# A change to a kernel

A Trainium2 kernel in raw Bass. Each change is traced through the code before it is run; then its result is given, and at the end why.

## The inputs

From the reference program:

~~~python
D_MODEL = 1024
BATCH = 1
SEQ = 512
DEPTH = 2
N_MIXERS = 2
N_HGRN_LAYERS = (DEPTH + 1) // 2
N_ATTN_LAYERS = DEPTH // 2
HGRN_EXPAND = 128
HGRN_HEADS = D_MODEL // HGRN_EXPAND
HGRN_KEY_DIM = HGRN_EXPAND
HGRN_VAL_DIM = D_MODEL // HGRN_HEADS
HGRN_QK_WIDTH = HGRN_HEADS * HGRN_KEY_DIM
HGRN_V_WIDTH = HGRN_HEADS * HGRN_VAL_DIM
HGRN_IN_WIDTH = 2 * HGRN_QK_WIDTH + 2 * HGRN_V_WIDTH
HGRN_CHUNK = 64
ATTN_HEAD_DIM = 128
DILATED_GROUPS = ((128, 1), (512, 4), (2048, 16))
HEADS_PER_GROUP = 4
N_GROUPS = len(DILATED_GROUPS)
ATTN_HEADS = HEADS_PER_GROUP * N_GROUPS
ATTN_WIDTH = ATTN_HEADS * ATTN_HEAD_DIM
ROPE_THETA = 10000.0
D_FF = ((8 * D_MODEL // 3 + 255) // 256) * 256
NORM_EPS = 1e-6
DEPTH_2 = 1
D_RNN = D_MODEL
RG_HEADS = 4
RG_BLOCK = D_RNN // RG_HEADS
RG_C = 8.0
CONV4_WIDTH = 4
D_CONV = D_MODEL
CONV3_WIDTH = 3
D_FF_2 = ((8 * D_MODEL + 3 * 256 - 1) // (3 * 256)) * 256
PLE_DIM = 256
EPS = 1e-6
W_IN = sum(IN_SPLITS)
_drawn_inputs = setup_inputs
def setup_inputs(seed=0):
    out = dict(first_inputs(seed))
    for name, value in second_inputs(seed + 1).items():
        if name != "x":
            out[name + "_2"] = value
    return out
def setup_inputs(seed=0):
    import zlib
    import numpy as np
    out = dict(_drawn_inputs(seed))
    spreads = {}
    factors = {'hgrn_out_norm': 3.08,
     'b_rg_r_2': 61.482,
     'b_rg_i_2': 32.893,
     'g_ple_2': 7.301,
     'norm_ffn': 3.586,
     'attn_w_qkv': 3.229,
     'attn_w_out': 3.226}
    for name, (base, spread) in spreads.items():
        noise = np.random.default_rng([zlib.crc32(name.encode()), seed]).standard_normal(out[name].shape)
        drawn = base * np.exp(spread * noise) if base else spread * noise
        out[name] = __import__('jax').numpy.asarray(drawn.astype(out[name].dtype))
    for name, factor in factors.items():
        out[name] = (out[name] * factor).astype(out[name].dtype)
    return out
~~~

## The kernel

This version passes the check below. Parts that the changes do not touch are left out, as marked.

~~~python
from contextlib import ExitStack
import numpy as np
import concourse.bass as bass
from concourse import mybir
F32 = mybir.dt.float32
F32R = mybir.dt.float32r
U8 = mybir.dt.uint8
ALU = mybir.AluOpType
ACT = mybir.ActivationFunctionType
AX_X = mybir.AxisListType.X
P = 128
S = 512
DM = 1024
KC = DM // P
DFF = 2816
FT = DFF // P
TT = S // P
HG = 8
AH = 12
GH = 4
# ... lines 21 to 26 stand in the diff
MASKED = -1e30
RG_C = 8.0
V_NORM = 0
V_LB = V_NORM + 9 * KC
V_HG = V_LB + 3 * KC
V_C4W = V_HG + 1
# ... lines 33 to 38 left out
def panel_plan():
    at, first = 0, {}
# ... lines 41 to 50 left out
def group_plan():
    at, first = 0, {}
    for name, n in (("f", 4), ("q", 4), ("i", 4), ("g", 4), ("hgrn_out", 4),
# ... lines 54 to 57 left out
                    ("up2", FT), ("down2", 4), ("ple", 4), ("gate", 4)):
        first[name] = at
        at += n
    return first
SQ0 = [KC * m for m in range(5)] + [KC * (m + 1) for m in range(5, 8)]
# ... lines 63 to 68 stand in the diff
STEPS = len(LEVELS) + 1
def mixer_order():
    f, q, i, g = PAN["f"], PAN["q"], PAN["i"], PAN["g"]
    order = [f, q, i, i + 1, i + 2, i + 3]
    for k in range(1, PAIRS):
        order += [f + k, q + k, g + k - 1]
    return order + [g + PAIRS - 1]
MIX = mixer_order()
HOUT = len(MIX)
# ... lines 78 to 83 left out
class Chain:
    def __init__(self, eng, sem):
        self.eng, self.sem, self.base, self.k, self.i, self.per = eng, sem, 0, 0, None, 0
    def now(self):
        return self.base + self.k if self.i is None else self.per * self.i + (self.base + self.k)
    def step(self, ins):
        ins.then_inc(self.sem, 1)
        self.k += 1
    def settle(self):
        self.eng.wait_ge(self.sem, self.now())
# ... lines 94 to 105 left out
def build(nc, wall, x_t, p_t, vecs_d, ident_d, cs_d, lmask_d, amask_d, sel_d, out_t):
    with ExitStack() as ctx:
        UNIT = 4 * S
        def sb(name, shape, dt=F32):
            return ctx.enter_context(nc.sbuf_tensor(name, shape, dt))
        def sem(name):
            return ctx.enter_context(nc.semaphore(name))
        h = sb("h", [P, KC, S])
        raw = sb("raw", [P, 2, PANEL])
# ... lines 115 to 121 stand in the diff
        ssq2 = sb("ssq2", [P, S])
# ... lines 123 to 129 stand in the diff
        lb = sb("lb", [P, 6, KC])
        spl = sb("spl", [P, 6, KC])
        lmask = sb("lmask", [P, len(LEVELS) + 1, P], U8)
        amask = sb("amask", [P, 4, P])
        region["sel"] = (nc.sbuf_base + 31) // 32 * 32
        sel = sb("sel", [P, GH, P])
        mst = sb("mst", [P, AH, TT])
# ... lines 137 to 144 left out
        def place(name, where, unit, shape, dt=F32):
            return nc.alloc_sbuf_tensor_at(name, shape, dt, offset=region[where] + int(unit * UNIT))
# ... lines 147 to 155 left out
        key = [place(f"key{e}", "a", 20 + 2 * e, [P, 2 * S]) for e in range(2)]
        decay = [place(f"decay{e}", "a", 24 + 2 * e, [P, 2 * S]) for e in range(2)]
        val = place("val", "a", 28, [P, TT, DM])
        gate = place("gate", "a", 36, [P, 4, S])
        scores_of_pair = [place(f"score_pair{e}", "a", 40 + 2 * e, [P, 2 * S]) for e in range(2)]
# ... lines 161 to 184 left out
        asq = place("asq", "a", 40, [P, 2, S])
        gel = place("gel", "a", 42, [P, 2, S])
# ... lines 187 to 192 stand in the diff
        MS = PB[4]
        def pair(g):
            return PB[2 * (g % 2)], PB[2 * (g % 2) + 1]
        def token_bank(n_th, t):
            return PB[6 + t] if n_th == 0 and t < 2 else PB[(2, 3, 6, 7)[t]] if n_th == 2 else PB[t]
# ... lines 198 to 211 left out
        dve_chain = sem("dve_chain")
        masks_ready = sem("masks_ready")
# ... lines 214 to 219 stand in the diff
        rstd_ready = sem("rstd_ready")
        gains_joined = sem("gains_joined")
# ... lines 222 to 236 left out
        gate_ready = sem("gate_ready")
# ... lines 238 to 246 left out
        lev_free = sem("lev_free")
# ... lines 248 to 251 left out
        ket_ready = sem("ket_ready")
        kv_done = sem("kv_done")
# ... lines 254 to 259 stand in the diff
        oh_ready = sem("oh_ready")
        rot_ready = sem("rot_ready")
# ... lines 262 to 315 left out
        def vec(first, j):
            return vecs[:, first + j:first + j + 1]
        def vec_i(first, i, step, s):
            return vecs[:, bass.ds(i * step + (first + s), 1)]
        def span_of(l):
            return 1 << (l - 1)
        def decay_at(p, l):
# ... lines 323 to 325 left out
            at = 2 * S - 4 * S // m
            return decay[p % 2][:, at:at + 2 * S // m]
        def halves_of(t, l):
            m = span_of(l)
            b = t.rearrange("p (n c) -> p n c", c=2 * m)
            return b[:, :, 0:m], b[:, :, m:2 * m]
# ... lines 332 to 338 left out
        def level_bank(l):
            return PB[5 + l % 2]
        def ends_of(p, l):
            t = decay_at(p, l).rearrange("p (n two) -> p n two", two=2)
            to = [P, S // span_of(l), span_of(l)]
            return t[:, :, 0:1].to_broadcast(to), t[:, :, 1:2].to_broadcast(to)
        def tail_bank(hd):
            return PB[5] if hd == HG - 1 else PB[7]
        def root_bank(hd):
            return PB[6] if hd == HG - 1 else MS
        def key_bank(hd):
            return PB[hd - 1] if hd >= HG - 2 else tail_bank(hd)
        def root_of(hd):
            return rstd if hd == HG - 1 else rstd2
# ... lines 353 to 399 left out
        def _(sp):
# ... lines 401 to 424 left out
            sp.dma_start(ident[:], ident_d).then_inc(const_loaded, 16)
# ... lines 426 to 438 left out
            sp.dma_start(un[:], p_t.rearrange("(k p) s -> p k s", p=P)).then_inc(p_loaded, 16)
            load_panels(PAN["down2"] + 4, PAN["ple"])
            for p in range(PAN["ple"], PAN["end"]):
                at = PAN["end"] - 1 if p == PAN["ple"] else p - 1
                sp.wait_ge(lo_ready, p - 1)
                sp.dma_start(raw[:, p % 2, :], wall[at]).then_inc(raw_loaded[p % 2], 16)
# ... lines 445 to 454 left out
        def _(pool):
# ... lines 456 to 470 left out
            def lo_piece(p, a, b):
                s = p % 2
                if a == 0:
                    pool.wait_ge(hi_ready, p + 1)
                for k in range(a, b):
                    c = slice(k * S, (k + 1) * S)
                    ins = nc.gpsimd.tensor_tensor(w_lo[:, s, c], raw[:, s, c], w_hi[:, s, c].bitcast(F32), ALU.subtract)
                if b == 4:
                    ins.then_inc(lo_ready, 1)
# ... lines 480 to 488 left out
            def fold_keys(p, l):
                pool.wait_ge(lev_done, 2 * STEPS * p + 2 * l + 2)
                if l > 1:
                    pool.wait_ge(decay_made, (STEPS - 1) * p + l - 1)
                low = halves_of(key[p % 2], l)[0]
                nc.gpsimd.tensor_tensor(low, low, ends_of(p, l)[1], ALU.mult).then_inc(kend_ready, 1)
            nc.gpsimd.memset(ones[:], 1.0).then_inc(consts_ready, 1)
# ... lines 496 to 504 left out
            pool.wait_ge(sum_added, 6)
            lo_piece(1, 0, 4)
            lo_piece(2, 0, 4)
            lo_piece(3, 0, 4)
            decays(0)
            for n in range(4, 6):
# ... lines 511 to 521 stand in the diff
                    lo_piece(8 + 3 * p, 2, 4)
                    fold_keys(p, 5)
                    decays(p + 1)
                    fold_keys(p, 6)
# ... lines 526 to 533 stand in the diff
                pool.wait_ge(rstd_out, t + 1)
                pool.wait_ge(h_ready, KC * 7 + 10)
                for j in range(OUT_SPLIT, KC):
# ... lines 537 to 539 left out
        def _(act):
            ch = Chain(act, act_chain)
            def af(out, in_, func, **k):
                return nc.scalar.activation(out, in_, func, **k)
            def conv(p, i=None, step=2):
# ... lines 545 to 549 left out
                else:
                    act.wait_ge(raw_loaded[s], i * (8 * step) + 16 * (p // 2 + s))
                    act.wait_ge(panel_done, i * step + (p - 1))
                af(w_hi[:, s, :], raw[:, s, :], ACT.Copy).then_inc(hi_ready, 1)
            def squares(m, j):
# ... lines 555 to 557 left out
                for a in range(2 if m == TWIN else 1):
                    n = SQ0[m] + (2 * j + a if m == TWIN else j)
                    if n >= 2:
                        act.wait_ge(sum_added, n - 1)
                    k = {"scale": vec(GAIN[m], j)} if a else {}
                    af(sq[:, n % 2, :], h[:, j, :], ACT.Square, **k).then_inc(sq_ready, 1)
            def gain_of(m, j):
                return vec(GAIN[m] + (KC if m == TWIN else 0), j)
            def upper(m, j):
                if m == 0:
                    if j:
                        act.wait_ge(x_loaded[j // 2], 16)
                else:
                    act.wait_ge(h_ready, KC * (m - 1 if m <= TWIN else m) + j + 1)
# ... lines 572 to 577 stand in the diff
                    ch.link(af(rstd2[:], MS[:], ACT.Ln, bias=eps[:, 0:1], scale=1.0 / DM))
                    af(rstd2[:], rstd2[:], ACT.Exp, scale=-0.5).then_inc(r4_ready, 1)
                    act.wait_ge(t5_ready, 1)
                    ch.link(af(rstd[:], sq[:, 0, :], ACT.Ln, bias=eps[:, 0:1], scale=1.0 / DM))
                    af(rstd[:], rstd[:], ACT.Exp, scale=-0.5).then_inc(r5_ready, 1)
                    return
                ch.step(af(rstd[:], MS[:], ACT.Ln, bias=eps[:, 0:1], scale=1.0 / DM))
# ... lines 585 to 587 left out
                af(rstd[:], rstd[:], ACT.Exp, scale=-0.5).then_inc(rstd_ready, 1)
# ... lines 589 to 596 left out
            def residual(p0, per, m, ahead=False):
                for q in range(4):
# ... lines 599 to 602 left out
                    for j in (2 * q, 2 * q + 1):
                        upper(m, j)
                    if not (ahead and q < 2):
# ... lines 606 to 611 stand in the diff
                    if s == 0:
                        norm_scale(m)
                    act.wait_ge(sgin_ready, FT * f + s + 1)
                    af(sq[:, s, :], sq[:, s, :], ACT.Silu).then_inc(sg_ready, 1)
                with act.Fori(0, FT // 2 - 1) as i:
                    for s in range(2):
                        conv(PAN[f"up{f}"] + s + 4, i)
                        act.wait_ge(sgin_ready, i * 2 + (FT * f + s + 3))
                        af(sq[:, s, :], sq[:, s, :], ACT.Silu).then_inc(sg_ready, 1)
# ... lines 621 to 623 left out
            def first_upper(n):
                a, b = FIRST_CUTS[n], FIRST_CUTS[n + 1]
                act.wait_ge(first_loaded[n], 16)
                af(w_hi[:, 0, a * HALF:b * HALF], raw[:, 0, a * HALF:b * HALF], ACT.Copy).then_inc(first_hi, 1)
# ... lines 628 to 641 left out
            af(lb[:, 0:3, :], lb[:, 0:3, :], ACT.Exp).then_inc(lb_exp, 1)
            af(spl[:, 1, :], spl[:, 1, :], ACT.Exp).then_inc(lam_exp, 1)
# ... lines 644 to 651 left out
            def gates(p):
                act.wait_ge(gin_ready, p + 1)
                t = gate[:, 2 * p % 4:2 * p % 4 + 2, :]
                af(t, t, ACT.Silu).then_inc(gate_ready, 1)
# ... lines 656 to 670 left out
            def keys_by_token(hd):
                act.wait_ge(ket_done, hd + 1)
                if hd:
                    act.wait_ge(kv_done, hd if hd < HG - 1 else hd - 1)
                af(keys_turned(hd), key_bank(hd)[:, 0:3 * P].rearrange("p (c d) -> p c d", d=P), ACT.Copy)\
                    .then_inc(ket_ready, 1)
            def head_squares(hd):
                act.wait_ge(o_done, hd + 1)
# ... lines 679 to 692 stand in the diff
            def tail(hd, step):
                if step == 0:
                    keys_by_token(hd)
                elif step == 2:
                    head_squares(hd)
                elif step == 3:
                    root(hd)
            for p in range(PAIRS):
                if p:
                    conv(7 + 3 * p)
# ... lines 703 to 709 stand in the diff
                        sigmoids(p + 1)
                    if p < PAIRS - 1 and l == 5:
                        conv(9 + 3 * p)
                        queries(p + 1)
            keys_by_token(HG - 2)
            keys_by_token(HG - 1)
# ... lines 716 to 725 left out
            def exps(hd):
                act.wait_ge(max_ready, hd + 1)
                r = 4 * (hd % 2)
                for n in range(TT):
# ... lines 730 to 732 left out
                    if hd < GH and n:
                        ins = af(s_ab[1][:, n, :], s_ab[1][:, n, :], ACT.Exp, bias=cols[:, r + 1, n:n + 1],
                                 scale=ATT_SCALE, accum_out=cols[:, r + 3, n:n + 1])
# ... lines 736 to 742 left out
            def halves(g, t):
                for c in range(2):
                    bank = qk_banks(g, t)[c]
                    act.wait_ge(qk_ready, 4 * g + t)
                    af(rot[0:64, c, :], bank[64:128, :], ACT.Copy)
                    af(rot[64:128, c, :], bank[0:64, :], ACT.Copy).then_inc(rot_ready, 1)
# ... lines 749 to 766 left out
            def weighted_upper(hd):
                act.wait_ge(prod_ready, hd + 1)
                af(ao_hi[:, hd, :], factor_bank(hd)[:], ACT.Copy).then_inc(aohi_ready, 1)
# ... lines 770 to 806 left out
            af(erow[:], erow[:], ACT.Exp, scale=ATT_SCALE).then_inc(row_exp, 1)
# ... lines 808 to 813 left out
            for g in range(3):
                act.wait_ge(fac_made, g + 1)
                af(fac[0:GH, g, :], erow[:, g, :], ACT.Copy).then_inc(fac_upper, 1)
# ... lines 817 to 837 left out
            for t in range(4):
                for c in range(2):
                    j = 2 * t + c
                    act.wait_ge(rx_scaled, j + 1)
                    af(x4[:, j, :], rx_banks(t)[c][:], ACT.Identity, scale=vec(V_C4W + 3 * KC, j),
                       bias=vec(V_C4B, j)).then_inc(rx_tapped, 1)
                if t < 3:
                    conv(PAN["rx"] + t + 3)
                for j in (2 * t, 2 * t + 1):
                    act.wait_ge(x4_made, j + 1)
                    af(x4_hi[:, j, :], x4[:, j, :], ACT.Copy).then_inc(x4_upper, 1)
# ... lines 849 to 852 left out
            for s in range(2):
                for q in range(4):
# ... lines 855 to 858 left out
                    for c in range(2):
# ... lines 860 to 862 left out
                        else:
                            if j >= 2:
                                act.wait_ge(xi_ready, j - 1)
                            af(un[:, c, :], rg_banks(q)[c][:], ACT.Sigmoid, bias=vec(V_BI, j)).then_inc(ig_ready, 1)
# ... lines 867 to 878 left out
            for j in range(KC):
# ... lines 880 to 882 left out
                af(sq[:, s, :], rr[:, j, :], ACT.Tanh, scale=spl[:, 0, j:j + 1]).then_inc(decay_ready, 1)
                af(asq[:, s, :], rr[:, j, :], ACT.Exp, scale=spl[:, 5, j:j + 1]).then_inc(decay_ready, 1)
                af(rr[:, j, :], rr[:, j, :], ACT.Exp, scale=spl[:, 4, j:j + 1]).then_inc(decay_ready, 1)
                conv(PAN["bg"] + j + 2)
                act.wait_ge(bin_ready, j + 1)
                af(un[:, s, :], un[:, s, :], ACT.Tanh, scale=0.5).then_inc(sgc_ready, 1)
# ... lines 889 to 893 left out
            for j in range(KC):
# ... lines 895 to 898 left out
                af(sq[:, s, :], sq[:, s, :], ACT.Gelu_apprx_tanh).then_inc(gel_ready, 1)
                af(un[:, s, :], un[:, s, :], ACT.Tanh, scale=0.5).then_inc(gel_ready, 1)
# ... lines 901 to 903 left out
                af(m_hi[:, j, :], un[:, s, :], ACT.Copy, scale=0.5).then_inc(mhi_ready, 1)
# ... lines 905 to 919 left out
            for q in range(3):
                if q < 2:
                    conv(PAN["gate"] + q + 2)
                for c in range(2):
                    j = 2 * q + c
                    act.wait_ge(pin_ready, j + 1)
                    af(sgate[:, j, :], sgate[:, j, :], ACT.Tanh, scale=0.5).then_inc(sgate_ready, 1)
# ... lines 927 to 929 left out
            def part_gate(t, c):
                act.wait_ge(pin_ready, 6 + 2 * t + c + 1)
                x = sgate[:, 6 + c, tokens(t)]
                af(x, x, ACT.Tanh, scale=0.5).then_inc(sgate_ready, 1)
# ... lines 934 to 939 left out
            def last_factor(t):
                af(sum_bank(t)[:, tokens(t)], rstd[:, tokens(t)], ACT.Exp, scale=-0.5).then_inc(rstd_ready, 1)
            def last_factor_out(t):
                act.wait_ge(rstd_ready, 8 + t)
                af(rstd[:, tokens(t)], rstd[:, tokens(t)], ACT.Exp, scale=-0.5).then_inc(rstd_out, 1)
# ... lines 945 to 963 left out
        def _(dve):
            ch = Chain(dve, dve_chain)
            tt, ts, stt = nc.vector.tensor_tensor, nc.vector.tensor_scalar, nc.vector.scalar_tensor_tensor
            cp = nc.vector.tensor_copy
            def lower(m, j):
                dve.wait_ge(uhi_ready, KC * m + j + 1)
                stt(u_lo[:, j, :], h[:, j, :], vec(GAIN[m] + (KC if m == TWIN else 0), j), u_hi[:, j, :].bitcast(F32),
                    ALU.mult, ALU.subtract).then_inc(u_ready, 1)
            def sums(m, j):
                for a in range(2 if m == TWIN else 1):
# ... lines 974 to 978 left out
                    else:
                        dve.wait_ge(sum_added, n)
                        ins = tt(total[:], total[:], sq[:, n % 2, :], ALU.add)
                    ins.then_inc(sum_added, 1)
            def residual(p0, g0, per, r, m):
                for q in range(4):
# ... lines 985 to 989 left out
                    dve.sem_inc(group_free, 1)
                    for c in range(2):
# ... lines 992 to 997 stand in the diff
                dve.wait_ge(ready, before + 2)
                dve.sem_inc(group_free, 1)
            def ffn(f, r, m):
                dve.wait_ge(rstd_ready, m + 1)
                with dve.Fori(0, FT // 2) as i:
                    ch.enter(i, 4)
                    for s in range(2):
                        g = GRP[f"up{f}"] + s
                        dve.wait_ge(panel_done, i * 2 + (PAN[f"up{f}"] + s + 1))
                        tt(sq[:, s, :], pair(g)[0][:], rstd[:], ALU.mult).then_inc(sgin_ready, 1)
                        tt(un[:, s, :], pair(g)[1][:], rstd[:], ALU.mult).then_inc(group_free, 1)
# ... lines 1009 to 1012 left out
                        tt(act_lo[:, i * 2 + s, :], un[:, s, :], act_hi[:, i * 2 + s, :].bitcast(F32),
                           ALU.subtract).then_inc(act_ready, 1)
                ch.leave(FT // 2)
                if f == 2:
                    dve.wait_ge(p_loaded, 16)
                    ch.link(cp(p_hi[:], un[:]))
                    tt(p_lo[:], un[:], p_hi[:].bitcast(F32), ALU.subtract).then_inc(pf_ready, 1)
# ... lines 1020 to 1036 left out
            tt(twin, vecs[:, GAIN[TWIN]:GAIN[TWIN] + KC], twin, ALU.mult).then_inc(gains_joined, 1)
# ... lines 1038 to 1062 left out
            def keys(p):
# ... lines 1064 to 1066 left out
                ts(key[p % 2][:], forget[:], -1.0, 1.0, ALU.mult, ALU.add).then_inc(key_ready, 1)
# ... lines 1068 to 1072 left out
            def first_decay(p):
                dve.wait_ge(query_ready, p + 1)
                if p > 1:
                    dve.wait_ge(o_done, 2 * p - 2)
# ... lines 1077 to 1084 left out
            def gate_in(p):
                n = at_g(p)
                dve.wait_ge(panel_done, n + 1)
                both_scaled(n, gate[:, 2 * p % 4:2 * p % 4 + 2, :].rearrange("p c s -> p (c s)"), gin_ready, p)
            def take_products(p, a):
                n = 2 * STEPS * p + a
# ... lines 1091 to 1098 stand in the diff
                dve.wait_ge(lev_free, n)
                bank = level_bank(l)[:].rearrange("p (a n c) -> p a n c", a=2 * TT, c=span_of(l))
                nc.vector.copy_predicated(later_half(scores_of_pair[p % 2][:], l), level_mask(l), bank)\
                    .then_inc(lev_free, 2)
            def chunk_states(hd):
                bank, to = tail_bank(hd), states_of(hd)
# ... lines 1105 to 1107 left out
                if hd:
                    dve.wait_ge(o_done, hd if hd < HG - 1 else hd - 1)
                ch.link(cp(to[:, 0, :], bank[:, 0:P]))
                for c in range(1, 3):
                    ins = stt(to[:, c, :], to[:, c - 1, :], ends[:, c:c + 1], bank[:, c * P:(c + 1) * P],
                              ALU.mult, ALU.add)
# ... lines 1114 to 1126 stand in the diff
                tt(o_lo[:, hd, :], out, o_hi[:, hd, :].bitcast(F32), ALU.subtract).then_inc(oh_ready, 1)
# ... lines 1128 to 1135 stand in the diff
            keys(0)
            first_decay(0)
# ... lines 1138 to 1147 left out
            ch.link(stt(spl[:, 0, :], spl[:, 3, :], 2.0, spl[:, 0, :], ALU.mult, ALU.add))
            ch.link(ts(spl[:, 0, :], spl[:, 0, :], RG_C, None, ALU.mult))
            ts(spl[:, 4, :], spl[:, 0, :], -1.0, None, ALU.mult)
# ... lines 1151 to 1172 stand in the diff
                        elif l == 3:
                            forgets(p + 1)
                        elif l == 5:
                            keys(p + 1)
                            query_in(p + 1)
                        elif l == 7:
# ... lines 1179 to 1191 stand in the diff
                for c in range(2):
                    j = (t // 2) * AH + GH * g + 2 * (t % 2) + c
                    dve.wait_ge(rot_ready, 2 * (4 * g + t) + c + 1)
                    bank = qk_banks(g, t)[c][:]
                    ch.step(tt(bank, bank, cs[:, 0, :], ALU.mult))
# ... lines 1197 to 1206 left out
            def maxima(hd):
# ... lines 1208 to 1210 left out
                bank = score_bank(hd)[:].rearrange("p (n c) -> p n c", c=P)
# ... lines 1212 to 1284 left out
            def weighted(hd):
                dve.wait_ge(fac_done, hd + 1)
                dve.wait_ge(oraw_ready, hd + 1)
                bank = factor_bank(hd)[:]
                tt(bank, o_raw[:, hd, :], bank, ALU.mult).then_inc(prod_ready, 1)
# ... lines 1290 to 1301 left out
            tt(sq[:, 0, :], sq[:, 0, :], PB[5][:], ALU.mult).then_inc(t5_ready, 1)
# ... lines 1303 to 1328 left out
            def x4_lower(t):
                for j in (2 * t, 2 * t + 1):
                    dve.wait_ge(x4_upper, j + 1)
                    tt(x4_lo[:, j, :], x4[:, j, :], x4_hi[:, j, :].bitcast(F32), ALU.subtract).then_inc(x4_ready, 1)
# ... lines 1333 to 1339 left out
            for j in range(KC):
# ... lines 1341 to 1344 left out
                stt(h[:, j, :], h[:, j, :], vec(GAIN[TWIN], j), rstd2[:], ALU.mult, ALU.mult).then_inc(h_ready, 1)
# ... lines 1346 to 1351 left out
            for j in range(KC):
                dve.wait_ge(ig_ready, j + 1)
                tt(x4[:, j, :], x4[:, j, :], un[:, j % 2, :], ALU.mult).then_inc(xi_ready, 1)
# ... lines 1355 to 1361 left out
            for j in range(KC):
                s, g = j % 2, GRP["bg"] + j
                dve.wait_ge(decay_ready, 3 * j + 3)
                stt(m2[:, j, :], asq[:, s, :], 1.0, sq[:, s, :], ALU.add, ALU.mult).then_inc(m2_ready, 1)
                dve.wait_ge(panel_done, PAN["bg"] + j + 1)
                tt(un[:, s, :], pair(g)[1][:], rstd[:], ALU.mult).then_inc(bin_ready, 1)
# ... lines 1368 to 1374 left out
            for j in range(KC):
                s, g = j % 2, GRP["yg"] + j
                dve.wait_ge(panel_done, PAN["yg"] + j + 1)
                tt(sq[:, s, :], pair(g)[0][:], rstd[:], ALU.mult).then_inc(yin_ready, 1)
                tt(un[:, s, :], pair(g)[1][:], rstd[:], ALU.mult).then_inc(yin_ready, 1)
# ... lines 1380 to 1386 left out
                tt(un[:, s, :], un[:, s, :], cc[:, j, :], ALU.add).then_inc(merged_ready, 1)
# ... lines 1388 to 1393 left out
            def gated(j, n, cut):
# ... lines 1395 to 1397 left out
                stt(h[:, j, cut], x, 0.5, h[:, j, cut], ALU.mult, ALU.add).then_inc(h_ready, 1)
            def last_gain(j, n, cut):
                dve.wait_ge(sq_ready, SQ0[7] + n + 1)
                ts(h[:, j, cut], h[:, j, cut], vec(GAIN[7], j), None, ALU.mult).then_inc(gained, 1)
            dve.wait_ge(rstd_ready, 7)
            for q in range(3):
                g = GRP["gate"] + q
                dve.wait_ge(panel_done, PAN["gate"] + q + 1)
# ... lines 1406 to 1408 left out
                if q == 0:
                    dve.wait_ge(group_free, GRP["gate"] + 2)
# ... lines 1411 to 1413 left out
                for j in (2 * q, 2 * q + 1):
                    dve.wait_ge(sq_ready, SQ0[7] + j + 1)
                    if j == 0:
                        ins = cp(ssq[:], sq8[:, j, :])
                    else:
                        dve.wait_ge(sum_added, SQ0[7] + j)
                        ins = tt(ssq[:], ssq[:], sq8[:, j, :], ALU.add)
                    ins.then_inc(sum_added, 1)
# ... lines 1422 to 1451 left out
        def _(pe):
            def mm(out, lhsT, rhs, start=True, stop=True):
                return nc.tensor.matmul(out, lhsT, rhs, start=start, stop=stop, skip_group_check=True)
            def at(c, i, step):
                return c if i is None else i * step + c
            def panel(p, g, x_hi, x_lo, i=None, pstep=2, gstep=2, ks=tuple(range(KC)), first=True, last=True,
# ... lines 1458 to 1461 left out
                pe.wait_ge(hi_ready, at(p + 1, i, pstep))
                if first and free:
                    pe.wait_ge(*free)
                elif first:
                    pe.wait_ge(group_free, at(g + 1, i, gstep))
# ... lines 1467 to 1482 left out
                pe.wait_ge(lo_ready, at(p + 1, i, pstep))
# ... lines 1484 to 1493 left out
            def first_panel():
                w = [t[:, 0, :].rearrange("p (k c) -> p k c", c=HALF) for t in (w_hi, w_lo)]
                pe.wait_ge(group_free, 1)
                for k in range(KC):
                    if k in FIRST_CUTS:
                        pe.wait_ge(first_hi, FIRST_CUTS.index(k) + 1)
# ... lines 1500 to 1528 left out
            def by_tokens(p0, g, n_th, tile_of, beside=None):
                for s in range(2):
# ... lines 1531 to 1534 left out
                    for t in range(TT):
# ... lines 1536 to 1539 left out
                        for n in range(4):
                            k = 4 * s + n
                            for a, (x, v) in enumerate(((u_hi, w[0]), (u_lo, w[0]), (u_hi, w[1]))):
                                ins = mm(token_bank(n_th, t)[:], tile_of(x[:, k, :], t), v[:, n, :], k == 0 and a == 0,
                                         k == KC - 1 and a == 2)
                        if t == TT - 1:
                            ins.then_inc(panel_done, 1)
                        elif s:
                            ins.then_inc(tok_done, 1)
# ... lines 1549 to 1558 stand in the diff
                ins.then_inc(ms_ready, 1)
            def token_columns():
                pe.wait_ge(rstd_ready, 3)
                for k in range(2 * TT):
                    bank, tile_of = ((PB[5], near), (MS, far))[k // TT]
                    ins = nc.tensor.transpose(near(bank, k % TT), tile_of(rstd, k % TT), ident[:])
                ins.then_inc(columns_done, 1)
            def last_sum(t):
                pe.wait_ge(sum_added, SQ0[7] + 6)
                mm(sum_bank(t)[:, tokens(t)], ones[:], ssq[:, tokens(t)], True, False)
                for c in range(2):
                    pe.wait_ge(sq_ready, SQ0[7] + 6 + 2 * t + c + 1)
# ... lines 1571 to 1595 left out
            def near(t, n):
                return t[:, n * P:(n + 1) * P]
            def far(t, n):
                return t[:, n::TT]
            def ffn(f, m):
                project(f"up{f}", FT, u_hi, u_lo, m)
# ... lines 1602 to 1609 stand in the diff
                by_tokens(2 + 2 * t, 2 + 2 * t, t, near)
            def k_step(n, k, x_hi, x_lo):
                w = [t[:, n % 2, :].rearrange("p (k c) -> p k c", c=HALF) for t in (w_hi, w_lo)]
# ... lines 1613 to 1615 left out
                for c in range(2):
                    for a, (v, x) in enumerate(((w[0], x_hi), (w[0], x_lo), (w[1], x_hi))):
                        ins = mm(pair(n)[c][:], v[:, k, c * P:(c + 1) * P], x[:, k, :], k == 0 and a == 0,
                                 k == KC - 1 and a == 2)
                if k == KC - 1:
                    ins.then_inc(panel_done, 1)
# ... lines 1622 to 1627 stand in the diff
                if a == 0 and l == 0:
                    pe.wait_ge(query_ready, p + 1)
                    pe.wait_ge(key_ready, p + 1)
                elif a == 0:
# ... lines 1632 to 1634 left out
                if a == 0:
                    if l == 0 and p or l == 1:
                        pe.wait_ge(lev_free, 2 * STEPS * p + 2 * l)
                    elif l > 2:
# ... lines 1639 to 1648 stand in the diff
                if hd >= HG - 2:
                    pe.wait_ge(lev_free, 2 * STEPS * PAIRS - 2 * (HG - 1 - hd))
                elif hd:
                    pe.wait_ge(on_ready, hd)
                for c in range(TT - 1):
                    ins = nc.tensor.transpose(near(key_bank(hd), c), near(key[hd // 2 % 2], TT * (hd % 2) + c), ident[:])
                ins.then_inc(ket_done, 1)
            def chunk_states(hd):
                pe.wait_ge(ket_ready, hd + 1)
                if hd == HG - 2:
                    pe.wait_ge(on_ready, hd)
# ... lines 1660 to 1662 left out
            def outputs(hd):
                pe.wait_ge(states_ready, hd + 1)
                pe.wait_ge(qdec_ready, STEPS * (hd // 2 + 1))
                pe.wait_ge(lev_free, 2 * STEPS * (hd // 2 + 1))
                bank = tail_bank(hd)
                for c in range(TT):
                    ins = mm(near(bank, c), near(val[:, c, :], hd), near(scores[hd % 4], c), True, c == 0)
                    if c:
                        ins = mm(near(bank, c), states_of(hd)[:, c - 1, :], near(q_dec[hd // 2 % 2], TT * (hd % 2) + c),
# ... lines 1672 to 1681 stand in the diff
                elif step == 1:
                    chunk_states(hd)
                elif step == 2:
# ... lines 1685 to 1744 left out
            def weigh(hd):
                g, c = hd // GH, (hd % GH) * P
                bank = weigh_bank(hd)
# ... lines 1748 to 1760 left out
            def factor(hd):
# ... lines 1762 to 1766 left out
                mm(factor_bank(hd)[:], sel_r[:, hd % GH, :], fac[:, hd // GH, :]).then_inc(fac_done, 1)
# ... lines 1768 to 1943 left out
def _constants():
# ... lines 1945 to 1950 left out
    lmask = np.stack([*lm, a == b], axis=1).astype(np.float32)
# ... lines 1952 to 1956 left out
    return np.eye(P, dtype=np.float32), cs.astype(np.float32), lmask, amask.astype(np.float32), sel
def kernel(**inputs):
# ... lines 1959 to 1961 left out
    ident, cs, lmask, amask, sel = _constants()
# ... lines 1963 to 1974 left out
~~~

## The check

Each version is built for the chip and then run in the instruction-level simulator with its race detector on. The run must end, and the outputs must be finite and agree with the reference within bounds. A version can fail by a data race, a semaphore race, a deadlock, NaN or inf, wrong values, a read of memory that it has not written, or a refusal by the build. The simulator fills memory that was never written with NaN and refuses most reads of bytes that still belong to an earlier tile.

## Change 1, to the kernel above

~~~diff
--- before.py
+++ after.py
@@ -21,6 +21,8 @@
 PLE = 256
 PANEL = 2048
 HALF = PANEL // KC
+LEAST_BLOCK = 16
+CUT = 32
 LEVELS = (64, 32, 16, 8, 4, 2, 1)
 EPS = 1e-6
 ATT_SCALE = 128 ** -0.5
@@ -63,6 +65,9 @@
 GAIN = [V_NORM + KC * m for m in range(5)] + [V_NORM + KC * (m + 1) for m in range(5, 8)]
 TWIN = 4
 OUT_SPLIT = 6
+SPLIT_HEADS = 4
+def splits_before(m):
+    return m - 1 + (m > TWIN)
 PAN = panel_plan()
 GRP = group_plan()
 PAIRS = HG // 2
@@ -115,7 +120,7 @@
         w_hi = sb("w_hi", [P, 2, PANEL], F32R)
         w_lo = sb("w_lo", [P, 2, PANEL], F32R)
         sq = sb("sq", [P, 2, S])
-        region = {"un": (nc.sbuf_base + 31) // 32 * 32}
+        region = {"un": (nc.sbuf_base + 31) // 32 * 32, "sq": (nc.sbuf_base + 31) // 32 * 32 - 2 * UNIT}
         un = sb("un", [P, 2, S])
         ssq = sb("ssq", [P, S])
         region["ssq2"] = (nc.sbuf_base + 31) // 32 * 32
@@ -123,7 +128,8 @@
         rstd2 = sb("rstd2", [P, S])
         rstd = sb("rstd", [P, S])
         rcol = sb("rcol", [P, 2 * TT])
-        ones = sb("ones", [P, P])
+        ones_r = sb("ones_r", [P, P], F32R)
+        ones = ones_r[:].bitcast(F32)
         ident = sb("ident", [P, P])
         vecs = sb("vecs", [P, V_ALL])
         eps = sb("eps", [P, 1])
@@ -187,6 +193,8 @@
         side = place("side", "a", 0, [P, KC, S])
         sgate = place("sgate", "a", 8, [P, KC, S])
         sq8 = place("sq8", "a", 16, [P, KC, S])
+        sum_hi = [place(f"sum_hi{a}", where, 0, [P, S], F32R) for a, where in enumerate(("sq", "un"))]
+        sum_lo = [place(f"sum_lo{a}", where, 1, [P, S], F32R) for a, where in enumerate(("sq", "un"))]
         p_hi = place("p_hi", "ssq2", 0, [P, 2, S], F32R)
         p_lo = place("p_lo", "un", 0, [P, 2, S], F32R)
         PB = [ctx.enter_context(nc.psum_tensor(f"bank{i}", [P, S], F32)) for i in range(8)]
@@ -214,6 +222,8 @@
         h_ready = sem("h_ready")
         sq_ready = sem("sq_ready")
         sum_added = sem("sum_added")
+        sum_upper = sem("sum_upper")
+        sum_split = sem("sum_split")
         ms_ready = sem("ms_ready")
         columns_done = sem("columns_done")
         columns_scaled = sem("columns_scaled")
@@ -254,6 +264,8 @@
         states_ready = sem("states_ready")
         o_done = sem("o_done")
         osq_ready = sem("osq_ready")
+        osq_upper = sem("osq_upper")
+        osq_split = sem("osq_split")
         oms_done = sem("oms_done")
         orstd_ready = sem("orstd_ready")
         on_ready = sem("on_ready")
@@ -511,11 +523,11 @@
                 lo_piece(n, 0, 4)
             for p in range(PAIRS):
                 lo_piece(6 + 3 * p, 0, 4) if p == 0 else lo_piece(6 + 3 * p, 2, 4)
-                lo_piece(7 + 3 * p, 0, 2)
-                fold_keys(p, 1)
-                lo_piece(7 + 3 * p, 2, 4)
-                fold_keys(p, 2)
                 if p < PAIRS - 1:
+                    lo_piece(7 + 3 * p, 0, 2)
+                    fold_keys(p, 1)
+                    lo_piece(7 + 3 * p, 2, 4)
+                    fold_keys(p, 2)
                     fold_keys(p, 3)
                     lo_piece(8 + 3 * p, 0, 2)
                     fold_keys(p, 4)
@@ -526,8 +538,13 @@
                     lo_piece(9 + 3 * p, 0, 2)
                     fold_keys(p, 7)
                 else:
+                    fold_keys(p, 1)
+                    fold_keys(p, 2)
                     for l in range(3, STEPS):
                         fold_keys(p, l)
+                        if l != 6:
+                            k = (3, 4, 5, 7).index(l)
+                            lo_piece(HOUT, k, k + 1)
             lo_panels(HOUT + 1, PAN["end"])
             for t in range(2):
                 pool.wait_ge(gained, OUT_SPLIT + 2 * (t + 1))
@@ -572,6 +589,10 @@
                 if m == TWIN and j == 0:
                     act.wait_ge(gains_joined, 1)
                 af(u_hi[:, j, :], h[:, j, :], ACT.Copy, scale=gain_of(m, j)).then_inc(uhi_ready, 1)
+            def upper_sums(m):
+                for a in range(2 if m == TWIN else 1):
+                    act.wait_ge(sum_added, SQ0[m] + (2 * KC - 1 + a if m == TWIN else KC))
+                    af(sum_hi[a][:], (ssq2 if a else ssq)[:], ACT.Copy).then_inc(sum_upper, 1)
             def norm_scale(m):
                 act.wait_ge(ms_ready, m + 1)
                 if m == TWIN:
@@ -606,6 +627,8 @@
                         conv(p0 + per * (q + 1) + 1)
                     for j in (2 * q, 2 * q + 1):
                         squares(m, j)
+                if m < 6:
+                    upper_sums(m)
             def ffn(f, m):
                 for s in range(2):
                     conv(PAN[f"up{f}"] + s + 2)
@@ -679,14 +702,19 @@
                 if hd > 1:
                     act.wait_ge(oms_done, hd - 1)
                 af(sq[:, hd % 2, :], tail_bank(hd)[:], ACT.Square).then_inc(osq_ready, 1)
+                if hd < SPLIT_HEADS:
+                    act.wait_ge(osq_ready, hd + 1)
+                    if hd:
+                        act.wait_ge(oms_done, hd)
+                    af(sum_hi[1][:], sq[:, hd % 2, :], ACT.Copy).then_inc(osq_upper, 1)
             def root_log(hd):
                 act.wait_ge(oms_done, hd + 1)
                 if 0 < hd < HG - 1:
-                    act.wait_ge(on_ready, hd)
+                    act.wait_ge(orstd_ready, hd)
                 ch.step(af(root_of(hd)[:], root_bank(hd)[:], ACT.Ln, bias=eps[:, 0:1], scale=1.0 / P))
             def root_exp(hd):
                 ch.settle()
-                af(root_of(hd)[:], root_of(hd)[:], ACT.Exp, scale=-0.5).then_inc(orstd_ready, 1)
+                af(root_bank(hd)[:], root_of(hd)[:], ACT.Exp, scale=-0.5).then_inc(orstd_ready, 1)
             def root(hd):
                 root_log(hd)
                 root_exp(hd)
@@ -703,7 +731,7 @@
                 for l in range(STEPS):
                     if p:
                         tail(2 * p - 2 + l // 4, l % 4)
-                        if l == (1 if p < PAIRS - 1 else 2):
+                        if l == 1:
                             gates(p - 1)
                     if p < PAIRS - 1 and l == 2:
                         conv(8 + 3 * p)
@@ -992,6 +1020,12 @@
                         lower(m, 2 * q + c)
                     for c in range(2):
                         sums(m, 2 * q + c)
+                for a in range(0 if m == 6 else 2 if m == TWIN else 1):
+                    dve.wait_ge(sum_upper, splits_before(m) + a + 1)
+                    if m == TWIN:
+                        dve.wait_ge(sum_added, SQ0[m] + 2 * KC)
+                    tt(sum_lo[a][:], (ssq2 if a else ssq)[:], sum_hi[a][:].bitcast(F32), ALU.subtract)\
+                        .then_inc(sum_split, 1)
             def scaled_pair(g, tiles, ready, before):
                 for c in range(2):
                     tt(tiles[c], pair(g)[c][:], rstd[:], ALU.mult).then_inc(ready, 1)
@@ -1091,8 +1125,8 @@
                 dve.wait_ge(lev_done, n + 1)
                 bank = PB[5 + a][:].rearrange("p (n c) -> p n c", c=P)
                 s3 = scores[(2 * p + a) % 4][:].rearrange("p (n c) -> p n c", c=P)
-                tt(s3, bank, ident[:].rearrange("p (n c) -> p n c", n=1).to_broadcast([P, TT, P]), ALU.mult)\
-                    .then_inc(lev_free, 1)
+                own = lmask[:, len(LEVELS):len(LEVELS) + 1, :].to_broadcast([P, TT, P])
+                nc.vector.copy_predicated(s3, own, bank).then_inc(lev_free, 1)
             def take_level(p, l):
                 n = 2 * STEPS * p + 2 * l
                 dve.wait_ge(lev_done, n + 2)
@@ -1114,13 +1148,17 @@
                     if c == 1:
                         ch.link(ins)
                 ins.then_inc(states_ready, 1)
-            def head_scaled(hd):
+            def head_lower(hd):
+                dve.wait_ge(osq_upper, hd + 1)
+                tt(sum_lo[1][:], sq[:, hd % 2, :], sum_hi[1][:].bitcast(F32), ALU.subtract).then_inc(osq_split, 1)
+            def head_taken(hd):
+                dve.wait_ge(o_done, hd + 1)
+                dve.wait_ge(gate_ready, hd // 2 + 1)
+                t = gate[:, hd % 4, :]
+                stt(t, tail_bank(hd)[:], vec(V_HG, 0), t, ALU.mult, ALU.mult).then_inc(on_ready, 1)
+            def head_normed(hd):
+                dve.wait_ge(on_ready, hd + 1)
                 dve.wait_ge(orstd_ready, hd + 1)
-                stt(root_bank(hd)[:], tail_bank(hd)[:], vec(V_HG, 0), root_of(hd)[:], ALU.mult, ALU.mult)\
-                    .then_inc(on_ready, 1)
-            def head_gated(hd):
-                dve.wait_ge(on_ready, hd + 1)
-                dve.wait_ge(gate_ready, hd // 2 + 1)
                 out = root_bank(hd)[:]
                 ch.link(tt(out, out, gate[:, hd % 4, :], ALU.mult))
                 ch.link(cp(o_hi[:, hd, :], out))
@@ -1128,8 +1166,8 @@
             def tail(hd, step):
                 if step == 1:
                     chunk_states(hd)
-                elif step == 3:
-                    head_scaled(hd)
+                elif step == 2:
+                    head_taken(hd)
             forget_in(0)
             query_in(0)
             forgets(0)
@@ -1151,22 +1189,28 @@
             ts(spl[:, 5, :], spl[:, 0, :], -2.0, None, ALU.mult)
             dve.wait_ge(const_loaded, 80)
             cp(lmask[:], lmask_f[:]).then_inc(masks_ready, 1)
+            dve.wait_ge(masks_ready, 1)
+            for e in range(2):
+                ins = nc.vector.memset(scores_of_pair[e][:], 0.0)
+            ch.step(ins)
             cp(sel_r[:], sel[:]).then_inc(sel_ready, 1)
-            dve.wait_ge(masks_ready, 1)
+            ch.settle()
             for p in range(PAIRS):
                 for l in range(STEPS):
                     if l == 0:
                         take_products(p, 0)
                         take_products(p, 1)
                     else:
+                        if 0 < p < PAIRS - 1 and l % 4 == 3:
+                            head_lower(2 * p - 2 + l // 4)
                         fold_queries(p, l)
                         take_level(p, l)
-                    if p and l == (1 if p < PAIRS - 1 else 2):
+                    if p and l == 1:
                         gate_in(p - 1)
                     if l == 4 and p:
-                        head_gated(2 * p - 2)
+                        head_normed(2 * p - 2)
                     if l == 0 and p > 1:
-                        head_gated(2 * p - 3)
+                        head_normed(2 * p - 3)
                     if p < PAIRS - 1:
                         if l == 2:
                             forget_in(p + 1)
@@ -1179,13 +1223,14 @@
                             first_decay(p + 1)
                     if p:
                         tail(2 * p - 2 + l // 4, l % 4)
-            head_gated(HG - 3)
+            head_normed(HG - 3)
+            gate_in(PAIRS - 1)
             chunk_states(HG - 2)
             chunk_states(HG - 1)
-            gate_in(PAIRS - 1)
-            for hd in (HG - 2, HG - 1):
-                head_scaled(hd)
-                head_gated(hd)
+            head_taken(HG - 2)
+            head_taken(HG - 1)
+            head_normed(HG - 2)
+            head_normed(HG - 1)
             residual(PAN["hgrn_out"], GRP["hgrn_out"], 1, 0, 1)
             ffn(0, 1, 1)
             def rotate(g, t):
@@ -1549,10 +1594,14 @@
                         if beside:
                             beside(s, t)
             def norm(m):
-                pe.wait_ge(sum_added, SQ0[m] + (2 * KC if m == TWIN else KC))
-                ins = mm(MS[:], ones[:], ssq[:])
-                if m == TWIN:
-                    ins = mm(PB[5][:], ones[:], ssq2[:])
+                if 0 < m < 6:
+                    for a, bank in enumerate((MS, PB[5]) if m == TWIN else (MS,)):
+                        pe.wait_ge(sum_split, splits_before(m) + a + 1)
+                        mm(bank[:], ones_r[:], sum_hi[a][:], True, False)
+                        ins = mm(bank[:], ones_r[:], sum_lo[a][:], False, True)
+                else:
+                    pe.wait_ge(sum_added, SQ0[m] + KC)
+                    ins = mm(MS[:], ones[:], ssq[:])
                 if m == 0:
                     for t in range(TT):
                         ins = mm(PB[5][:, t:t + 1], near(ssq, t), ones[:, 0:1])
@@ -1602,8 +1651,8 @@
                 residual(f"down{f}", act_hi, act_lo, (0, 8, 16, FT), (act_ready, FT * f))
             pe.sem_inc(group_free, 2)
             pe.wait_ge(consts_ready, 1)
-            for _ in range(17):
-                ins = mm(PB[7][:, 0:P], ones[:], ones[:])
+            for n in range(17):
+                ins = mm(near(PB[5], n % TT), ones[:], ones[:])
             first_panel()
             panel(1, 1, u_hi, u_lo, m=0, norm_at=KC)
             for t in range(2):
@@ -1622,6 +1671,9 @@
             def out_step(n, k):
                 pe.wait_ge(oh_ready, k + 1)
                 k_step(n, k, o_hi, o_lo)
+            def early_late(bank, k, q, m, b, col):
+                early, late = slice(2 * m * b, 2 * m * b + m), slice(2 * m * b + m, 2 * m * (b + 1))
+                return mm(bank[early, col + m * b:col + m * (b + 1)], k[:, early], q[:, late])
             def level(p, l, a):
                 n = 2 * STEPS * p + 2 * l + a
                 q = query if l == 0 else q_dec[p % 2]
@@ -1639,10 +1691,18 @@
                         pe.wait_ge(lev_free, 2 * STEPS * p + 2 * l - 2)
                 for c in range(TT * a, TT * a + TT):
                     if l == 0:
-                        ins = mm(near(PB[5 + a], c - TT * a), near(key[p % 2], c), near(q, c))
+                        for b in range(P // CUT):
+                            at = slice(CUT * b, CUT * (b + 1))
+                            ins = mm(near(PB[5 + a], c - TT * a)[at, at], near(key[p % 2], c)[:, at], near(q, c)[:, at])
+                    elif span_of(l) >= LEAST_BLOCK:
+                        for b in range(P // (2 * span_of(l))):
+                            ins = early_late(near(level_bank(l), c // 2), near(key[p % 2], c), near(q, c),
+                                             span_of(l), b, (c % 2) * P // 2)
                     else:
-                        ins = mm(level_bank(l)[:, c * P // 2:(c + 1) * P // 2], near(key[p % 2], c),
-                                 halves_of(near(q, c), l)[1])
+                        for b in range(P // CUT):
+                            at, to = slice(CUT * b, CUT * (b + 1)), c * P // 2 + b * CUT // 2
+                            ins = mm(level_bank(l)[at, to:to + CUT // 2], near(key[p % 2], c)[:, at],
+                                     halves_of(near(q, c)[:, at], l)[1])
                 ins.then_inc(lev_done, 1)
             def keys_by_token(hd):
                 pe.wait_ge(kend_ready, (STEPS - 1) * (hd // 2 + 1))
@@ -1672,10 +1732,15 @@
                                  False, True)
                 ins.then_inc(o_done, 1)
             def mean_squares(hd):
-                pe.wait_ge(osq_ready, hd + 1)
                 if 0 < hd < HG - 1:
                     pe.wait_ge(oh_ready, hd)
-                mm(root_bank(hd)[:], ones[:], sq[:, hd % 2, :]).then_inc(oms_done, 1)
+                if hd < SPLIT_HEADS:
+                    pe.wait_ge(osq_split, hd + 1)
+                    mm(root_bank(hd)[:], ones_r[:], sum_hi[1][:], True, False)
+                    mm(root_bank(hd)[:], ones_r[:], sum_lo[1][:], False, True).then_inc(oms_done, 1)
+                else:
+                    pe.wait_ge(osq_ready, hd + 1)
+                    mm(root_bank(hd)[:], ones[:], sq[:, hd % 2, :]).then_inc(oms_done, 1)
             def tail(hd, step):
                 if step == 0:
                     keys_by_token(hd)
~~~

### Trace

1. Hunks in order.
 - Constants `LEAST_BLOCK`, `CUT`, `SPLIT_HEADS`, `splits_before`.
 - Region "sq"; `ones_r` in F32R with `ones` as its F32 view.
 - `sum_hi`/`sum_lo` placed over `sq` and `un`; four new semaphores.
 - Pool: HOUT `lo_piece` calls spread among the last pair's `fold_keys`.
 - ACT: `upper_sums`, the split in `head_squares`, `root_log`'s wait, `root_exp`'s target, `gates` at l==1.
 - DVE: `sum_lo`, predicated diagonal, `head_lower`/`head_taken`/`head_normed`, memsets of the score tiles, moved `gate_in`.
 - PE: split `norm`, warm-up into PB[5], blocked level matmuls, split `mean_squares`.

2. Placement. `UNIT` is 2048 bytes and `sq` is 4096, so "sq" minus 2*UNIT is the start of `sq`. `sum_hi[0]` is sq[:,0] and `sum_lo[0]` is sq[:,1]; `sum_hi[1]` and `sum_lo[1]` are the halves of `un`. Nothing grows.

3. Split norm counts. `splits_before` gives 0,1,2,3,5 for m=1..5, with TWIN adding two. m=1: ACT waits `sum_added` 16, when both sq slots have been read, and writes slot 0. DVE waits `sum_upper` 1 and writes slot 1. PE waits `sum_split` 1. TWIN: SQ0=32, so a=0 waits 47; the last ssq sum is n=46 from slot 0, so slot 0 is free. Slot 1 is read by n=47, and DVE waits 48 before writing it. m=6 takes the old path on all three engines. The next writers of `sq` and `un` wait for `rstd_ready` or `t5` work that follows `ms_ready`, which PE raises after its last matmul.

4. Is F32R `ones_r` legal when Pool writes it as F32? The value 1.0 survives rounding, and its bytes are written under the same tensor before `consts_ready`. The Trainium skill does not say whether a producer must name the rounded type, so some risk of a refusal stays.

5. Blocked products. l=0: four 32x32 diagonal blocks per chunk, containing the whole diagonal. l=1..4: 2m is at most 16, so each pair of halves lies inside a 32 block; columns `c*64 + 16b` match the later-half order. l=5: m=16, output partitions 32b..32b+15. l=6: starts 0 and 64. l=7: 0:64. Every start is a multiple of 32, and K stays 128. Each matmul starts and stops its own result, so cleared written-bits lose no partial sum.

6. `copy_predicated` still reads the whole bank. Are the other cells written? The warm-up's 17 matmuls now cover all four quarters of PB[5]. PB[6] is covered by `token_bank(0, 0)`, a full-bank write before the levels. Old finite values there are masked away.

7. Score tiles. The old multiply cleared the tile for each pair; now it is one memset. Masks are the same for every pair, so the same cells are rewritten and the rest stay zero. `own` is index 7 of `lmask`, the a==b plane. The memsets follow the wait on `masks_ready`, so the read of `lmask_f` has ended wherever it lies. `ch.step` on the second memset and `ch.settle` order both before `take_products`.

8. Heads, first trip hd=0: PE raises `o_done`=1, ACT squares, waits for its own `osq_ready` 1 and copies to un[:,0]. At p=1, l=3 DVE subtracts into un[:,1]; PE waits `osq_split` 1. Middle hd=2: ACT waits `oms_done` 2, so both matmuls of head 1 have read `un`. Last split head is 3, at p=2, l=7. For hd>=4 PE waits `osq_ready`. Lowers run only at p=1 and 2, exactly heads 0..3.

9. `on_ready` now comes from `head_taken`, without implying ACT's square. Can PE overwrite PB[7] under ACT? `mean_squares(hd-1)` at step 3 precedes `keys_by_token(hd)` at step 0 and waited for `osq_ready` or the split after it. `chunk_states(6)` likewise follows `mean_squares(5)`. Closed.

10. `root_exp` writes MS from `rstd2`. `ch.settle` follows the Ln, and PE reuses MS only after `oh_ready` hd, raised by `head_normed(hd-1)`. Dropping the `on_ready` wait is covered by `orstd_ready` hd, since DVE no longer reads `rstd2`. Algebra: o*gain*gate, then the root; the same product.

11. ACT's Square and DVE's `head_taken` both read `tail_bank(hd)` after `o_done` hd+1. For an even head below 6 `gate_ready` was raised at l=1, before the square, so nothing orders the two reads. The Trainium skill's PSUM page says that on silicon even two reads by ScalarE and VectorE in one bank and quadrant collide. No byte is written by either, so as a memory race it has no conflicting value; only a detector treating read with read as a bank conflict would stop it. This is the riskiest point and is not closed by a line.

12. Deadlock at `gate_in(2)`, now at p=3, l=1. Panel 14 is needed. ACT's `conv(16)` before tail (4,0) waits for `panel_done` 15, and PE's `chunk_states(4)` needs ACT's `ket_ready`. So panel 14 already had to end before DVE's own step 1, which follows `gate_in`. Closed. DVE's `head_taken` at the end of l=2 waits for PE step 2, the same shape as DVE `chunk_states` at l=1.

13. `gate_in(3)` moves before `chunk_states(6)`, needing panel 15. Pool finishes `lo_piece(HOUT)` after `fold_keys(3,7)`. PE's order of panels 15 and 16 against these is left out, so no cycle can be shown. Pool pieces: k=0,1,2,3 at l=3,4,5,7, one `lo_ready` increment, slot freed by the wait in `conv(16)`.

14. Last DVE sequence: taken 6, taken 7, normed 6, normed 7. Tail banks PB[7] and PB[5], root banks MS and PB[6], all distinct. `mean_squares(6)` needs `oh_ready` 6, given by `head_normed(5)` earlier.

15. Weighing: the counts, buffers and written cells hold. The riskiest new access is the shared read of `tail_bank` in step 11; behind it stand the F32 write of `ones_r` and the unseen PE order. The line that keeps it to reads alone is `on_ready` with PE's `mean_squares` wait before any rewrite. No printed line forces a failure, so a pass is the likelier forecast, with a bank conflict the main alternative.

Verdict before the run: it passes the check (chance of passing: 64 in 100).

### Result

The version failed with a data race.

~~~text
PsumBankConflict: PSUM bank conflict (core 0): DVE READ(bank7) and the earlier Activation READ(bank7) both use PSUM bank 7, partitions 0-31, and nothing orders them: the earlier instruction is Activation instruction #51 and engine DVE is only synchronized with Activation instructions through #50.
Prior Instruction I-638 : ACT Activation wait:S[o_done]>=1 out=[dt.float32@sq_set:[[1024, 128], [1, 512]]] in=[dt.float32@bank7_set:[[512, 128], [1, 512]], 0, 1, 0] func=ActivationFunctionType.Square  update:S[osq_ready]++1
Current Instruction I-2204 : DVE TensorScalarPtr wait:S[gate_ready]>=1 out=[dt.float32@gate_64_set:[[2048, 128], [1, 512]]] in=[dt.float32@bank7_set:[[512, 128], [1, 512]], dt.float32@vecs_set+96:[[185, 128], [1, 1]], dt.float32@gate_64_set:[[2048, 128], [1, 512]]] op0=AluOpType.mult reverse0=False op1=AluOpType.mult reverse1=False apply_transpose=False is_tensor_scalar_addr=False is_scalar_tensor_tensor=True is_tensor_tensor_scan=False negate_second_output=False  update:S[on_ready]++1
~~~

## Trying a fix

Step 11 found this fault: the ACT Square and the DVE `head_taken` both read bank7 after `o_done`, and `gate_ready`>=1 covers Activation only through #50, not #51. The DVE must wait for that head's `osq_ready`; one wait in `head_taken` serves every head.

~~~diff
--- before.py
+++ after.py
@@ -1154,4 +1154,5 @@
             def head_taken(hd):
                 dve.wait_ge(o_done, hd + 1)
+                dve.wait_ge(osq_ready, hd + 1)
                 dve.wait_ge(gate_ready, hd // 2 + 1)
                 t = gate[:, hd % 4, :]
~~~

`osq_ready` reaches hd+1 only when head hd's Square has ended, so the two reads of `tail_bank(hd)` are ordered, also for heads 6 and 7. The square needs `oms_done` of head hd-2, whose DVE inputs precede `head_taken(hd)`, so no printed cycle arises. The left-out ACT order after the last pair and a later fault of the large change remain risks. Chance of passing: 80 in 100.

The patched version passed the check.

The run confirms that waiting for `osq_ready` at hd + 1 orders the two reads, and the patch cures the fault; the patched version was not run on a chip. It gives up the overlap of DVE's product in `head_taken` with ACT's `Square` of the same head. The kept `o_done` wait is now redundant, because that `Square` waits for it already. Replacing it with the new wait would also serve.

## Why change 1 failed

Two engines may not use one PSUM bank and quadrant unordered, reads included. The message applies that rule, and the PSUM page of the Trainium skill states it. Before the change, `head_scaled` waited for `orstd_ready`, which passed through `oms_done` and so through the end of the square.

A chip would be harmed if the reads overlap: that page measured colliding ScalarE and VectorE reads raising the collision error, with mostly wrong data.

The trace in hindsight. Step 11 found the exact pair and closed nothing, yet argued it away: "as a memory race it has no conflicting value; only a detector treating read with read as a bank conflict would stop it". The PSUM page that the step cites also says that colliding readers return wrong data, so the dismissal fails for the chip as well. `head_squares` and `head_taken`, set side by side, showed the missing order before the run.

Step 11 also speaks only of even heads. Odd heads are exposed too: head 1 needs the same `gate_ready` 1, already raised.

Step 15 then states "No printed line forces a failure". For head 0 the two waits of `head_taken` cover nothing that ACT issues after `gates(0)`, so the missing order was a certain finding and the forecast of a pass did not follow from it.

Step 9 is right, but it covers only PE's rewrites. Step 4's doubt about `ones_r` is answered: the patched version keeps those lines and builds. The recounts in steps 3, 5 and 8 hold.

To carry over. When a consumer of a PSUM bank is moved ahead of a wait that passed through another engine's read of that bank, check that a remaining wait still covers that read. Two unordered reads by ScalarE and VectorE in one bank and quadrant are a fault in themselves.
